# A change to a kernel

A Trainium2 kernel in raw Bass. Each change is traced through the code before it is run; then its result is given, and at the end why.

## The inputs

From the reference program:

~~~python
D_MODEL = 1024
BATCH = 1
SEQ = 256
DEPTH = 2
DIFF_HEADS = 4
DIFF_QK_DIM = 64
DIFF_V_DIM = 2 * DIFF_QK_DIM
DIFF_WIDTH = DIFF_HEADS * DIFF_V_DIM
MLA_HEADS = 8
MLA_NOPE_DIM = 64
MLA_ROPE_DIM = 32
MLA_V_DIM = 64
MLA_Q_RANK = 384
MLA_KV_RANK = 256
MLA_WIDTH = MLA_HEADS * MLA_V_DIM
MIX_WIDTH = DIFF_WIDTH + MLA_WIDTH
ROPE_THETA = 10000.0
IN_DQ = DIFF_HEADS * 2 * DIFF_QK_DIM
IN_DK = DIFF_HEADS * 2 * DIFF_QK_DIM
IN_DV = DIFF_WIDTH
IN_MQ = MLA_Q_RANK
IN_MKV = MLA_KV_RANK + MLA_ROPE_DIM
IN_WIDTH = IN_DQ + IN_DK + IN_DV + IN_MQ + IN_MKV
N_BUCKETS = 32
MAX_EXACT = 16
MAX_DISTANCE = 128
D_FF = 2816
N_EXPERTS = 8
TOP_K = 2
Q_BLOCK = 128
NORM_EPS = 1e-6
ADA_CHUNKS = 6
kernel_name = 'hybrid_diffattn_mla_moe_adaln'
~~~

The reference program's inputs, by name, type and shape:

~~~text
x: float32 [1, 256, 1024]
c: float32 [1, 1024]
positions: int32 [1, 256]
w_ada: float32 [2, 1024, 6144]
b_ada: float32 [2, 6144]
g_attn: float32 [2, 1024]
w_in: float32 [2, 1024, 2208]
diff_lambda: float32 [2, 4, 64]
diff_subln_g: float32 [2, 128]
rel_bias: float32 [32, 4]
mla_q_norm: float32 [2, 384]
w_uq: float32 [2, 384, 768]
mla_kv_norm: float32 [2, 256]
w_ukv: float32 [2, 256, 1024]
w_o: float32 [2, 1024, 1024]
g_ffn: float32 [2, 1024]
ffn_w1: float32 [1, 1024, 2816]
ffn_w3: float32 [1, 1024, 2816]
ffn_w2: float32 [1, 2816, 1024]
moe_router: float32 [1, 1024, 8]
moe_w1: float32 [1, 8, 1024, 2816]
moe_w3: float32 [1, 8, 1024, 2816]
moe_w2: float32 [1, 8, 2816, 1024]
g_final: float32 [1024]
~~~

## The kernel

This version passes the check below. Parts that the changes do not touch are left out, as marked.

~~~python
import math
from contextlib import ExitStack
import concourse.bass as bass
from concourse import mybir
F32 = mybir.dt.float32
F32R = mybir.dt.float32r
I32 = mybir.dt.int32
U32 = mybir.dt.uint32
ALU = mybir.AluOpType
ACT = mybir.ActivationFunctionType
AX = mybir.AxisListType
P = 128
D = 1024
SEQ = 256
TILES = SEQ // P
KC = D // P
DEPTH = 2
DIFF_HEADS = 4
MLA_HEADS = 8
QK = 64
ROPE = 32
HALF = ROPE // 2
MD = QK + ROPE
Q_RANK = 384
KV_RANK = 256
MKV = KV_RANK + ROPE
BUCKETS = 32
D_FF = 2816
FB = 256
BLOCKS = D_FF // FB
EXPERTS = 8
SLOTS = P
MAX_OVER = (2 * SEQ) // (SLOTS + 1)
MAX_PASS = EXPERTS + MAX_OVER
EPS = 1e-6
MASKED = -1e30
NB = 512
UNIT = 2048
RAW = 11
HIS = 3
THETA = 10000.0
LAM_INIT = [0.8 - 0.6 * math.exp(-0.3 * l) for l in range(DEPTH)]
THRESHOLDS = list(range(1, 17)) + [math.ceil(16 * 8 ** ((b - 16) / 16) - 1e-9) for b in range(17, BUCKETS)]
IN_GROUPS = [("mq", 1536, Q_RANK), ("mkv", 1920, MKV), ("dq", 0, 512), ("dk", 512, 512), ("dv", 1024, 512)]
def static_units():
    units = []
    def ada(l, g):
        units.extend((("ada", l, g, kh), UNIT, False) for kh in range(2))
# ... lines 49 to 52 left out
        for gi, (_, _, w) in enumerate(IN_GROUPS):
# ... lines 54 to 69 left out
def ffn_order():
    out = []
    for j in range(BLOCKS):
        out += [("A", j), ("B", j)] + ([("C", j - 1)] if j else [])
    return out + [("C", BLOCKS - 1)]
CONSTS = {}
# ... lines 76 to 79 left out
N_CONST = _at
COLS = {}
# ... lines 82 to 86 left out
N_COLS = _at
def build(nc, x_in, pos_in, pos_cols, consts_in, cols_in, b_ada, rel_bias, diff_lambda, g_final, w_static, w_moe, out):
    UN = static_units()
    N_STATIC = len(UN)
    unit_of = {name: n for n, (name, _, _) in enumerate(UN)}
    offset, at = [], 0
    for _, cols, _ in UN:
        offset.append(at)
        at += P * cols
    split_units = [n for n, u in enumerate(UN) if u[2]]
    split_of = {UN[n][0]: h for h, n in enumerate(split_units)}
    N_SPLIT = len(split_units)
    FFN = ffn_order()
    UPP = len(FFN)
    ffn_index = {name: r for r, name in enumerate(FFN)}
    assert UPP % RAW == 0 and UPP % HIS == 0
    with ExitStack() as ctx:
        top = [(nc.sbuf_base + 63) // 64 * 64]
        def at_offset(name, shape, dt, offset):
            return nc.alloc_sbuf_tensor_at(name, shape, dt, offset=offset).ap()
        def size(shape):
            n = 4
            for s in shape[1:]:
                n *= s
            return (n + 31) // 32 * 32
        def sb(name, shape, dt=F32):
            t = at_offset(name, shape, dt, top[0])
            top[0] += size(shape)
            return t
        raw_at = top[0]
        raw = sb("raw", [P, RAW, UNIT])
        w_lo = at_offset("w_lo", [P, RAW, UNIT], F32R, raw_at)
        w_hi = sb("w_hi", [P, HIS, UNIT], F32R)
        x = sb("x", [P, TILES, D])
        TH = sb("TH", [P, KC, SEQ], F32R)
        TL = sb("TL", [P, KC, SEQ], F32R)
# ... lines 123 to 127 left out
        cols = sb("cols", [P, N_COLS])
# ... lines 129 to 219 left out
        bank = [ctx.enter_context(nc.psum_tensor(f"bank{i}", [P, NB], F32)) for i in range(8)]
        bank = [b[:] for b in bank]
        ADA = bank[7]
        def const(name):
            return consts[:, CONSTS[name][0]:CONSTS[name][1]]
        def col(name):
            return cols[:, COLS[name][0]:COLS[name][1]]
# ... lines 227 to 232 left out
        def sem(name):
            return ctx.enter_context(nc.semaphore(name))
# ... lines 235 to 237 left out
        hi_ready, lo_ready, unit_done = sem("hi_ready"), sem("lo_ready"), sem("unit_done")
# ... lines 239 to 244 left out
        kn_done, acc_act, acc_dve = sem("kn_done"), sem("acc_act"), sem("acc_dve")
# ... lines 246 to 283 left out
        NS = len(steps)
        def n_keys(s):
            return P * (steps[s][2] + 1)
        def wait(eng, s, value):
            if not isinstance(value, int) or value > 0:
                eng.wait_ge(s, value)
        class Unit:
            def __init__(self, name, p=None):
                if p is None:
                    self.n = unit_of[name]
                    self.slot, self.cols = self.n % RAW, UN[self.n][1]
                    self.loaded = 16 * (self.n // RAW + 1)
                    self.done = self.n + 1
                    self.split = UN[self.n][2]
                    if self.split:
                        self.h = split_of[name]
                        self.hi_slot, self.ready = self.h % HIS, self.h + 1
                        self.hi_free = split_units[self.h - HIS] + 1 if self.h >= HIS else 0
                else:
                    r = name
                    n = N_STATIC + r
                    self.slot, self.cols, self.split = n % RAW, UNIT, True
                    self.loaded = p * (16 * UPP // RAW) + 16 * (n // RAW + 1)
                    self.done = p * UPP + (n + 1)
                    self.hi_slot = (N_SPLIT + r) % HIS
                    self.ready = p * UPP + (N_SPLIT + r + 1)
                    self.hi_free = p * UPP + (n + 1 - HIS)
        def act_hi(eng, u):
            eng.wait_ge(raw_loaded[u.slot], u.loaded)
            wait(eng, unit_done, u.hi_free)
            nc.scalar.activation(w_hi[:, u.hi_slot, 0:u.cols], raw[:, u.slot, 0:u.cols], ACT.Copy).then_inc(hi_ready, 1)
        def dve_lo(eng, u):
            eng.wait_ge(hi_ready, u.ready)
            nc.vector.tensor_tensor(w_lo[:, u.slot, 0:u.cols], raw[:, u.slot, 0:u.cols],
                                    w_hi[:, u.hi_slot, 0:u.cols].bitcast(F32), ALU.subtract).then_inc(lo_ready, 1)
        def split_unit(h):
            return Unit(UN[split_units[h]][0])
        def acc_last(group):
            kind, l, *n = group
            return Unit({"in": ("in", l, *n, 1), "uq": ("uq", l, *n), "v": ("ukv", l), "wo": ("wo", l, *n, 1)}[kind])
        H_WO = [split_of[("wo", l, 0, 0)] for l in range(DEPTH)]
        block = ctx.enter_context(nc.Block())
        @block.sync
        def _(sp):
            sp.dma_start(x[:], x_in.rearrange("o (t p) n -> p (o t) n", p=P)).then_inc(x_loaded, 16)
            for n, (name, c, _) in enumerate(UN):
                if name == ("A", 3):
                    sp.wait_ge(acc_dve, 2)
                    sp.dma_start(gate_a[:], b_ada[1:2, 2 * D:3 * D].broadcast_to([P, D])).then_inc(gate_a_row, 16)
                if name == ("wo", 1, 0, 0):
                    sp.wait_ge(ffn_added, 1)
                    sp.dma_start(gate_f[:], b_ada[1:2, 5 * D:6 * D].broadcast_to([P, D])).then_inc(gate_f_row, 16)
                wait(sp, unit_done, n - RAW + 1)
                sp.dma_start(raw[:, n % RAW, 0:c],
                             w_static[offset[n]:offset[n] + P * c].rearrange("(p c) -> p c", p=P)).then_inc(raw_loaded[n % RAW], 16)
            def expert_units(p, expert):
                for r in range(UPP):
                    n = N_STATIC + r
                    sp.wait_ge(unit_done, p * UPP + (n - RAW + 1))
                    sp.dma_start(raw[:, n % RAW, :], w_moe[bass.ds(expert, 1), r].rearrange("e p c -> p (e c)"))\
                        .then_inc(raw_loaded[n % RAW], 16)
            expert_units(0, 0)
            sp.wait_ge(tables, 1)
            n_pass = sp.value_load(pass_i[0:1, MAX_PASS + 1:MAX_PASS + 2], min_val=EXPERTS, max_val=MAX_PASS)
            with sp.Fori(1, n_pass) as p:
                expert = sp.value_load(pass_i[0:1, bass.ds(p, 1)], min_val=0, max_val=EXPERTS - 1)
                expert_units(p, expert)
            sp.wait_ge(acc_dve, 4)
            sp.dma_start(gate_a[:], g_final.unsqueeze(0).broadcast_to([P, D])).then_inc(gate_a_row, 16)
            for t in range(TILES):
                sp.wait_ge(final_ready, t + 1)
                sp.dma_start(out[0, t * P:(t + 1) * P, :], xn[:, t, :]).then_inc(stored, 16)
            sp.wait_ge(stored, 16 * TILES)
        @block.gpsimd
        def _(pool):
            nc.gpsimd.memset(neg_half[:], -0.5).then_inc(pool_step, 1)
            pool.wait_ge(pool_step, 1)
            done = 1
            for (kind, l), r in rms.items():
                parts = {"lat": [(0, 2, Q_RANK), (2, 4, KV_RANK)], "sub": [(0, 8, 2 * QK)]}.get(kind, [(0, 2, D)])
                pool.wait_ge(ssq_ready, r + 1)
                for a, b, width in parts:
                    nc.gpsimd.tensor_scalar(ms[:, r, a:b], ssq[:, r, a:b], 1.0 / width, EPS, ALU.mult, ALU.add).then_inc(pool_step, 1)
                    done += 1
                pool.wait_ge(pool_step, done)
                b = parts[-1][1]
                nc.gpsimd.tensor_tensor(rstd[:, r, 0:b], ms[:, r, 0:b], neg_half[:, 0:b], ALU.pow).then_inc(rstd_ready, 1)
        @block.scalar
        def _(act):
            act.dma_start(cols[:], cols_in).then_inc(small_loaded, 16)
            act.dma_start(consts[:], consts_in).then_inc(small_loaded, 16)
            act.dma_start(pos_i[:], pos_cols).then_inc(small_loaded, 16)
# ... lines 376 to 388 left out
            nc.scalar.activation(cos[:], ang_c[:], ACT.Sin).then_inc(trig, 1)
            def squares(event, parts):
                for i, (src, dst, c) in enumerate(parts):
                    ins = nc.scalar.activation(dst, src, ACT.Square, accum_out=ssq[:, rms[event], c:c + 1])
                ins.then_inc(ssq_ready, 1)
            def x_squares(event):
                squares(event, [(x[:, t, :], xn[:, t, :], t) for t in range(TILES)])
            def ada_partials(G):
                act.wait_ge(unit_done, Unit(("ada", *ada_groups[G], 1)).done)
                wait(act, ada_comb, G - 1)
                nc.scalar.activation(ada_p[:, G % 2, :], ADA, ACT.Copy).then_inc(ada_part, 1)
            def evac_split(fill, scale, shift):
                f, s = fill_of[fill], sfill_of[fill]
                act.wait_ge(filled, f + 1)
                wait(act, split_t, 2 * (s - 1))
                for i in range(len(scale)):
                    ins = nc.scalar.activation(h32[:, s % 2, i * SEQ:(i + 1) * SEQ], bank[4 + f % 3][:, i * SEQ:(i + 1) * SEQ],
                                               ACT.Identity, bias=shift[i] if shift else 0.0, scale=scale[i])
                ins.then_inc(evacuated, 1)
            def evac_copy(fill, dst, rows=P):
                f = fill_of[fill]
                act.wait_ge(filled, f + 1)
                nc.scalar.activation(dst, bank[4 + f % 3][0:rows, :], ACT.Copy).then_inc(evacuated, 1)
            def evac_h(kind, l):
                k = 2 * l + (kind == "f")
                base = 24 if kind == "f" else 0
                act.wait_ge(mod_ready, k + 1)
                for i in range(4):
                    c = [2 * i, 2 * i + 1]
                    evac_split((kind, l, i), [mod_a[:, k, j:j + 1] for j in c], [mod[:, l, base + j:base + j + 1] for j in c])
            def evac_acc(group, dst0, dst1, width, view=None):
                q = acc_of[group]
                if group[0] == "kn":
                    act.wait_ge(kn_done, group[1] + 1)
                else:
                    act.wait_ge(unit_done, acc_last(group).done)
                for t, dst in ((0, dst0), (1, dst1)):
                    src = bank[2 * (q % 2) + t][:, 0:width]
                    ins = nc.scalar.activation(dst, view(src) if view else src, ACT.Copy)
                ins.then_inc(acc_act, 1)
            def attention(l):
                def copy_pT(s):
                    S = NS * l + s
                    act.wait_ge(pT_filled, S + 1)
                    wait(act, pv_done, S - 1)
                    w = 2 * n_keys(s)
                    nc.scalar.activation(pT[s % 2][:, 0:w], bank[3 + s % 2][:, 0:w], ACT.Copy).then_inc(pT_ready, 1)
                first = 4 if l == 0 else 22
                n_ada = 8 if l == 0 else 2
                for s in range(NS + 1):
                    S = NS * l + s
                    if s >= 2 and s % 2 == 0 and s // 2 <= n_ada:
                        ada_partials(first + s // 2 - 1)
                    if s < NS:
                        act.wait_ge(soft, 2 * (S + 1))
                        n = n_keys(s)
                        for hh in range(2):
                            nc.scalar.activation(probs[:, s % 3, hh, 0:n], probs[:, s % 3, hh, 0:n], ACT.Exp,
                                                 bias=neg_max[:, s, hh:hh + 1], accum_out=psum_p[:, s, hh:hh + 1]).then_inc(exped, 1)
                    if s:
                        copy_pT(s - 1)
# ... lines 450 to 505 left out
            def silu_part(j, tiles, up, base_s):
                act.wait_ge(unit_done, up.done)
                wait(act, act_done, base_s + tiles * j)
                for t in range(tiles):
                    b = bank[4 + t] if tiles == 2 else bank[2 + j % 2]
                    nc.scalar.activation(silu[:, t, :], b[:, 0:FB], ACT.Silu).then_inc(silu_done, 1)
            def aT_hi_part(j, tiles, base_h):
                act.wait_ge(aT_filled, base_h + (j + 1))
                b = bank[6 if tiles == 2 else 4]
                w = 2 * P * tiles
                nc.scalar.activation(aT[tiles][0][:, j % 2, 0:w], b[:, 0:w], ACT.Copy).then_inc(aT_hi_ready, 1)
            layer_attention(0)
            h0 = split_of[("A", 0)]
# ... lines 519 to 533 left out
            def evac_gathered(base):
                for b in range(2):
                    act.wait_ge(gathered, base * 2 + (b + 1))
                    if b == 0:
                        wait(act, xg_split, base * 2)
                    for c in range(4 * b, 4 * b + 4):
                        ins = nc.scalar.activation(xg32[:, c, :], bank[5 + b][:, (c % 4) * P:(c % 4 + 1) * P], ACT.Identity,
                                                   bias=mod[:, 1, 24 + c:25 + c], scale=mod_a[:, 3, c:c + 1])
                    ins.then_inc(xg_evac, 1)
# ... lines 543 to 575 left out
        def _(dve):
            steps_done = [0]
            def link(ins):
                steps_done[0] += 1
                ins.then_inc(dve_step, 1)
                dve.wait_ge(dve_step, steps_done[0])
            def mark(ins):
                steps_done[0] += 1
                ins.then_inc(dve_step, 1)
                return steps_done[0]
# ... lines 586 to 624 left out
            def bias_steps():
                for b in range(BUCKETS - 1):
                    wait(dve, dve_step, last_far[b % 2])
                    link(nc.vector.tensor_scalar(far[:, b % 2, :], dist[:], float(THRESHOLDS[b]), None, ALU.is_ge))
                    for h in range(DIFF_HEADS):
                        dve.wait_ge(dve_step, last_bias[h])
                        last_bias[h] = mark(nc.vector.scalar_tensor_tensor(
                            bias[:, h, :], far[:, b % 2, :], rb_step[:, b, h:h + 1], bias[:, h, :], ALU.mult, ALU.add))
                    last_far[b % 2] = last_bias[-1]
                    yield
            bias_work = bias_steps()
            def bias_more(n):
                for _ in range(n):
                    next(bias_work, None)
# ... lines 639 to 653 left out
            def normalise_x(event):
                r = rms[event]
                dve.wait_ge(rstd_ready, r + 1)
                for t in range(TILES):
                    ins = nc.vector.tensor_scalar(xn[:, t, :], x[:, t, :], rstd[:, r, t:t + 1], None, ALU.mult)
                ins.then_inc(xn_ready, 1)
            def split_fill(fill, chunk, n):
                f, s = fill_of[fill], sfill_of[fill]
                dve.wait_ge(evacuated, f + 1)
                src = h32[:, s % 2, 0:n * SEQ]
                hi = TH[:, chunk:chunk + n, :].rearrange("p c t -> p (c t)")
                lo = TL[:, chunk:chunk + n, :].rearrange("p c t -> p (c t)")
                nc.vector.tensor_copy(hi, src).then_inc(split_t, 1)
                dve.wait_ge(split_t, 2 * s + 1)
                nc.vector.tensor_tensor(lo, src, hi.bitcast(F32), ALU.subtract).then_inc(split_t, 1)
# ... lines 669 to 673 left out
                def part(i):
                    v = rot[:, i, 0:n]
                    if len(shape) == 4:
                        return v.rearrange("p (t h i) -> p t h i", t=shape[1], h=shape[2])
                    return v.rearrange("p (t i) -> p t i", t=shape[1])
# ... lines 679 to 683 left out
            def attention(l):
                kinds = {}
                def take_o(s):
                    S = NS * l + s
                    kind, hp, t, m = steps[s]
                    b = bank[5 + s % 2]
                    dve.wait_ge(recip, S + 1)
                    if kind == "diff" and m == 1:
                        link(nc.vector.tensor_scalar(rec_lam[:, s, :], rec[:, s, :], neg_lam[:, l:l + 1], None, ALU.mult))
                    dve.wait_ge(pv_done, S + 1)
                    if kind == "mla":
                        dst = o[:, t, NB + hp * P:NB + (hp + 1) * P].rearrange("p (a d) -> p a d", a=2)
                        nc.vector.tensor_tensor(dst, b[:, 0:P].rearrange("p (a d) -> p a d", a=2),
                                                rec[:, s, :].unsqueeze(2).to_broadcast([P, 2, QK]), ALU.mult).then_inc(o_ready, 1)
                    elif m == 0:
                        dst = o[:, t, hp * 2 * P:(hp + 1) * 2 * P].rearrange("p (a d) -> p a d", a=2)
                        nc.vector.tensor_tensor(dst, b[:, 0:2 * P].rearrange("p (a d) -> p a d", a=2),
                                                rec[:, s, :].unsqueeze(2).to_broadcast([P, 2, P]), ALU.mult).then_inc(o_ready, 1)
                    else:
                        dve.wait_ge(o_ready, S)
                        for hh in range(2):
                            dst = o[:, t, (2 * hp + hh) * P:(2 * hp + hh + 1) * P]
                            ins = nc.vector.scalar_tensor_tensor(dst, b[:, hh * P:(hh + 1) * P], rec_lam[:, s, hh:hh + 1], dst, ALU.mult, ALU.add)
                        ins.then_inc(o_ready, 1)
                first = 4 if l == 0 else 22
                n_ada = 8 if l == 0 else 2
                for s in range(NS + 2):
                    S = NS * l + s
                    if s < NS:
                        kind, hp, t, m = steps[s]
                        n = n_keys(s)
                        b = bank[s % 3].rearrange("p (a k) -> p a k", a=2)[:, :, 0:n]
                        at = 0 if t == 0 else P
                        if kind == "diff":
                            add, scale = bias[:, 2 * hp:2 * hp + 2, at:at + n], QK ** -0.5
                        else:
                            add, scale = const("mask")[:, at:at + n].unsqueeze(1).to_broadcast([P, 2, n]), MD ** -0.5
                        dve.wait_ge(scored, S + 1)
                        if s >= 3:
                            dve.wait_ge(pT_filled, S - 2)
                        w = probs[:, s % 3, :, 0:n]
                        nc.vector.scalar_tensor_tensor(w, b, scale, add, ALU.mult, ALU.add).then_inc(soft, 1)
                        dve.wait_ge(soft, 2 * S + 1)
                        nc.vector.tensor_reduce(neg_max[:, s, :], w, AX.X, ALU.max, negate=True).then_inc(soft, 1)
                    if 1 <= s <= NS:
                        dve.wait_ge(exped, 2 * S)
                        nc.vector.reciprocal(rec[:, s - 1, :], psum_p[:, s - 1, :]).then_inc(recip, 1)
                    if s >= 2 and s % 2 == 0 and s // 2 <= n_ada:
                        ada_take(first + s // 2 - 1)
                    if s >= 2:
                        take_o(s - 2)
            def layer_attention(l):
# ... lines 736 to 786 left out
                for nh in range(2):
                    q = acc_of[("wo", l, nh)]
                    if nh == 1:
                        for i in range(2):
                            dve_lo(dve, split_unit(H_WO[l] + 4 + i) if l == 0 else Unit(i, 0))
                    dve.wait_ge(unit_done, acc_last(("wo", l, nh)).done)
                    cs = slice(nh * NB, (nh + 1) * NB)
                    wait(dve, acc_dve, 2 * l + nh)
                    gated_add(gate_a, [(2 * (q % 2) + t, t, cs) for t in range(TILES)]).then_inc(acc_dve, 1)
                if l == 0:
                    dve_lo(dve, split_unit(H_WO[l] + 6))
                normalise_x(("f", l))
                for i in range(4):
                    split_fill(("f", l, i), 2 * i, 2)
            def gated_add(gate, parts):
                scaled, added = [], []
                wait(dve, dve_step, steps_done[0])
                for i in range(len(parts) + 1):
                    if i < len(parts):
# ... lines 806 to 816 left out
            def act_part(j, tiles, base_s):
                for t in range(tiles):
                    dve.wait_ge(silu_done, base_s + (tiles * j + t + 1))
                    if t == 0:
                        wait(dve, aT_filled, (base_s if isinstance(base_s, int) else base_s - BLOCKS) + j)
                    b = bank[4 + t] if tiles == 2 else bank[2 + j % 2]
                    nc.vector.tensor_tensor(act_f[:, t, :], b[:, FB:2 * FB], silu[:, t, :], ALU.mult).then_inc(act_done, 1)
            def aT_lo_part(j, tiles, base_h):
                dve.wait_ge(aT_hi_ready, base_h + (j + 1))
                b = bank[6 if tiles == 2 else 4]
                w = 2 * P * tiles
                nc.vector.tensor_tensor(aT[tiles][1][:, j % 2, 0:w], b[:, 0:w], aT[tiles][0][:, j % 2, 0:w].bitcast(F32), ALU.subtract).then_inc(aT_lo_ready, 1)
            layer_attention(0)
            h0 = split_of[("A", 0)]
# ... lines 831 to 840 left out
            aT_lo_part(BLOCKS - 1, 2, 0)
            dve.wait_ge(unit_done, Unit(("C", BLOCKS - 1)).done)
            gated_add(gate_f, [(b, b // 2, slice((b % 2) * NB, (b % 2 + 1) * NB)) for b in range(4)]).then_inc(ffn_added, 1)
            layer_attention(1)
            dve.wait_ge(xn_ready, 8)
# ... lines 846 to 849 left out
            link(nc.vector.tensor_copy(router_hi[:], col("router")))
            nc.vector.tensor_tensor(router_lo[:], col("router"), router_hi[:].bitcast(F32), ALU.subtract).then_inc(xn_split, 1)
            dve.wait_ge(routed, 1)
            link(nc.vector.tensor_copy(rl[:].rearrange("p t e -> p (t e)"), bank[7][:, 0:TILES * EXPERTS]))
# ... lines 854 to 875 left out
            def build_slots(p):
                for t in range(TILES):
                    ins = nc.vector.tensor_scalar(slot_of[:, t, :], iota, pos_t[:, t, bass.ds(p, 1)], sel_t[:, t, bass.ds(p, 1)],
                                                  ALU.is_equal, ALU.mult)
                ins.then_inc(slots_built, 1)
# ... lines 881 to 891 left out
                def pick(dst, src):
                    link(nc.vector.tensor_tensor_reduce(out=junk8[:], in0=over_hot[:, i, :], in1=src, scale=1.0, scalar=0.0,
                                                        op0=ALU.mult, op1=ALU.add, accum_out=dst))
# ... lines 895 to 902 left out
            def split_gathered(base):
                dve.wait_ge(xg_evac, base * 2 + 2)
                nc.vector.tensor_copy(xg_hi[:], xg32[:]).then_inc(xg_split, 1)
                dve.wait_ge(xg_split, base * 2 + 1)
                nc.vector.tensor_tensor(xg_lo[:], xg32[:], xg_hi[:].bitcast(F32), ALU.subtract).then_inc(xg_split, 1)
            split_gathered(0)
            dve.wait_ge(tables, 1)
            n_pass = dve.value_load(pass_i[0:1, MAX_PASS + 1:MAX_PASS + 2], min_val=EXPERTS, max_val=MAX_PASS)
            with dve.Fori(0, n_pass) as p:
# ... lines 912 to 932 left out
                for b in range(2):
                    dve.wait_ge(y_hi_ready, p * 2 + (b + 1))
                    cs = slice(b * NB, (b + 1) * NB)
                    nc.vector.tensor_tensor(y_lo[:, cs], bank[b], y_hi[:, cs].bitcast(F32), ALU.subtract).then_inc(y_lo_ready, 1)
                for i in range(4):
                    t, cs = i // 2, slice((i % 2) * NB, (i % 2 + 1) * NB)
# ... lines 939 to 944 left out
                nc.vector.tensor_tensor(x[:, t, :], x[:, t, :], moe_out[:, t, :], ALU.add).then_inc(moe_in_x, 1)
            r = rms[("final", 1)]
            dve.wait_ge(rstd_ready, r + 1)
            dve.wait_ge(gate_a_row, 48)
            for t in range(TILES):
                nc.vector.scalar_tensor_tensor(xn[:, t, :], x[:, t, :], rstd[:, r, t:t + 1], gate_a[:], ALU.mult, ALU.mult).then_inc(final_ready, 1)
        @block.tensor
        def _(pe):
            def products(dst, first, last, hi, lo, u, cs):
                wh, wl = w_hi[:, u.hi_slot, cs], w_lo[:, u.slot, cs]
                nc.tensor.matmul(dst, hi, wh, start=first, stop=False)
                nc.tensor.matmul(dst, hi, wl, start=False, stop=False)
                return nc.tensor.matmul(dst, lo, wh, start=False, stop=last)
            def chunk(c, t):
                ts = slice(t * P, (t + 1) * P)
                return TH[:, c, ts], TL[:, c, ts]
            def ada_unit(G, kh):
                l, g = ada_groups[G]
                u = Unit(("ada", l, g, kh))
                pe.wait_ge(raw_loaded[u.slot], u.loaded)
                if kh == 0:
                    wait(pe, ada_used, G)
                for k in range(4):
                    ins = nc.tensor.matmul(ADA[32 * k:32 * k + 32, :], cond_rep[:, 4 * kh + k, :], raw[:, u.slot, k * NB:(k + 1) * NB],
                                           start=(kh == 0), stop=(kh == 1), tile_position=(0, 32 * k))
                ins.then_inc(unit_done, 1)
            def ada_combine(G):
                l, g = ada_groups[G]
                pe.wait_ge(ada_part, G + 1)
                if g in (4, 5, 10, 11):
                    ins = nc.tensor.matmul(ADA, const("selrow"), ada_p[:, G % 2, :], start=True, stop=True)
                else:
                    for c in range(4):
                        ins = nc.tensor.matmul(ADA[:, c:c + 1], ada_p[:, G % 2, c * P:(c + 1) * P], const("selrow")[:, 0:1], start=True, stop=True)
                ins.then_inc(ada_comb, 1)
            def fill(name, blocks, need=None):
                f = fill_of[name]
                wait(pe, evacuated, f - 2)
                for i, (src, rows) in enumerate(blocks):
                    ins = nc.tensor.transpose(bank[4 + f % 3][0:rows, i * P:(i + 1) * P], src, ident)
                ins.then_inc(filled, 1)
            def fill_tokens(kind, l, src, chunks):
                for i in range((chunks + 1) // 2):
                    cs = [c for c in (2 * i, 2 * i + 1) if c < chunks]
                    fill((kind, l, i), [(src(t, c), P) for c in cs for t in range(TILES)])
            def acc_group(group, units, chunks_of, width, col_of=None):
                q = acc_of[group]
                if q >= 2:
                    s, v = acc_free[q - 2]
                    pe.wait_ge(s, v)
                for i, u in enumerate(units):
                    pe.wait_ge(lo_ready, u.ready)
                    cks = chunks_of[i]
                    for k, c in enumerate(cks):
                        for t in range(TILES):
                            hi, lo = chunk(c, t)
                            off = col_of(k) if col_of else k * width
                            ins = products(bank[2 * (q % 2) + t][:, 0:width], i == 0 and k == 0, i == len(units) - 1 and k == len(cks) - 1,
                                           hi, lo, u, slice(off, off + width))
                    yield i, ins
            def run_group(group, units, chunks_of, width):
                for i, ins in acc_group(group, units, chunks_of, width):
                    ins.then_inc(unit_done, 1)
            def attention(l):
                def score(s):
                    S = NS * l + s
                    kind, hp, t, m = steps[s]
                    n = n_keys(s)
                    if s >= 3:
                        pe.wait_ge(soft, 2 * (S - 3) + 1)
                    for hh in range(2):
                        dst = bank[s % 3][:, hh * SEQ:hh * SEQ + n]
                        if kind == "diff":
                            rows = slice(QK * m, QK * (m + 1))
                            q_, k_ = dT[rows, 0, hp, :], dT[rows, 1, hp, :]
                        else:
                            q_, k_ = mT[0:MD, 0, hp, :], mT[0:MD, 1, hp, :]
                        ins = nc.tensor.matmul(dst, q_[:, hh * SEQ + t * P:hh * SEQ + (t + 1) * P], k_[:, hh * SEQ:hh * SEQ + n],
                                               start=True, stop=True)
                    ins.then_inc(scored, 1)
                def transpose_probs(s):
                    S = NS * l + s
                    pe.wait_ge(exped, 2 * (S + 1))
                    if s >= 2:
                        pe.wait_ge(pT_ready, S - 1)
                    kb = n_keys(s) // P
                    for hh in range(2):
                        for k in range(kb):
                            i = hh * kb + k
                            ins = nc.tensor.transpose(bank[3 + s % 2][:, i * P:(i + 1) * P], probs[:, s % 3, hh, k * P:(k + 1) * P], ident)
                    ins.then_inc(pT_filled, 1)
                def values(s):
                    S = NS * l + s
                    kind, hp, t, m = steps[s]
                    pe.wait_ge(pT_ready, S + 1)
                    if s >= 2:
                        pe.wait_ge(o_ready, S - 1)
                    kb = n_keys(s) // P
                    dvw = P if kind == "diff" else QK
                    v = dv if kind == "diff" else vm
                    for hh in range(2):
                        h = 2 * hp + hh
                        for k in range(kb):
                            i = hh * kb + k
                            ins = nc.tensor.matmul(bank[5 + s % 2][:, hh * dvw:(hh + 1) * dvw], pT[s % 2][:, i * P:(i + 1) * P],
                                                   v[:, k, h * dvw:(h + 1) * dvw], start=(k == 0), stop=(k == kb - 1))
                    ins.then_inc(pv_done, 1)
                first = 4 if l == 0 else 22
                n_ada = 8 if l == 0 else 2
                pe.wait_ge(acc_act, acc_free[acc_of[("v", l)]][1])
                pe.wait_ge(evacuated, fill_of[("mT", l, 1, 3)] + 1)
                for s in range(NS + 2):
                    if s < NS:
                        score(s)
                    if s >= 2 and s % 2 == 0 and s // 2 <= n_ada:
                        ada_combine(first + s // 2 - 1)
                    if 1 <= s <= NS:
                        transpose_probs(s - 1)
                    if s >= 2:
                        values(s - 2)
                    if s < 2 * n_ada:
                        G = first + s // 2
                        ada_unit(G, s % 2)
            def layer_attention(l):
# ... lines 1069 to 1078 left out
                    for hp in range(2):
                        fill(("dT", l, qk, hp), [(src[:, t, (2 * hp + hh) * P:(2 * hp + hh + 1) * P], P) for hh in range(2) for t in range(TILES)])
                pe.wait_ge(split_t, 2 * (sfill_of[("ckv", l, 0)] + 1))
                for u in range(2):
                    run_group(("uq", l, u), [Unit(("uq", l, u))], [range(3)], 384)
                u = Unit(("ukv", l))
                for n, name in enumerate(("kn", "v")):
                    q = acc_of[(name, l)]
                    pe.wait_ge(*acc_free[q - 2])
                    pe.wait_ge(lo_ready, u.ready)
                    for k in range(2):
                        for t in range(TILES):
                            hi, lo = chunk(4 + k, t)
                            off = k * D + n * NB
                            ins = products(bank[2 * (q % 2) + t], k == 0, k == 1, hi, lo, u, slice(off, off + NB))
                    ins.then_inc(kn_done if n == 0 else unit_done, 1)
                pe.wait_ge(roped, l + 1)
                for qk in range(2):
                    for hp in range(4):
                        def src(t, h):
                            return qfull[:, t, h * MD:(h + 1) * MD] if qk == 0 else kfull[:, t, h, :]
                        fill(("mT", l, qk, hp), [(src(t, 2 * hp + hh), MD) for hh in range(2) for t in range(TILES)])
                attention(l)
                pe.wait_ge(o_ready, NS * (l + 1))
                pe.wait_ge(xn_ready, rms[("sub", l)] + 1)
                fill_tokens("o", l, lambda t, c: o[:, t, c * P:(c + 1) * P], KC)
                pe.wait_ge(split_t, 2 * (sfill_of[("o", l, 3)] + 1))
                for nh in range(2):
                    run_group(("wo", l, nh), [Unit(("wo", l, nh, kh)) for kh in range(2)], [range(4), range(4, 8)], NB)
                pe.wait_ge(xn_ready, rms[("f", l)] + 1)
                fill_tokens("f", l, lambda t, c: xn[:, t, c * P:(c + 1) * P], KC)
                pe.wait_ge(split_t, 2 * (sfill_of[("f", l, 3)] + 1))
            def up_half(j, kh, tiles, u, stationary, base_s):
                pe.wait_ge(lo_ready, u.ready)
                if kh == 0:
                    wait(pe, act_done, base_s + (2 * j if tiles == 2 else j - 1))
                for k in range(4):
                    for t in range(tiles):
                        hi, lo = stationary(4 * kh + k, t)
                        b = bank[4 + t] if tiles == 2 else bank[2 + j % 2]
                        ins = products(b, kh == 0 and k == 0, kh == 1 and k == 3, hi, lo, u, slice(k * NB, (k + 1) * NB))
                ins.then_inc(unit_done, 1)
            def transpose_act(j, tiles, base_s, base_h):
                pe.wait_ge(act_done, base_s + tiles * (j + 1))
                wait(pe, aT_lo_ready, base_h + j)
                b = bank[6 if tiles == 2 else 4]
                for c in range(2):
                    for t in range(tiles):
                        i = c * tiles + t
                        ins = nc.tensor.transpose(b[:, i * P:(i + 1) * P], act_f[:, t, c * P:(c + 1) * P], ident)
                ins.then_inc(aT_filled, 1)
            def down(j, tiles, u, base_h):
                pe.wait_ge(aT_lo_ready, base_h + (j + 1))
                pe.wait_ge(lo_ready, u.ready)
                for c in range(2):
                    for t in range(tiles):
                        i = c * tiles + t
                        hi, lo = aT[tiles][0][:, j % 2, i * P:(i + 1) * P], aT[tiles][1][:, j % 2, i * P:(i + 1) * P]
                        for half in range(2):
                            ins = products(bank[2 * t + half], j == 0 and c == 0, j == BLOCKS - 1 and c == 1, hi, lo, u,
                                           slice(c * D + half * NB, c * D + (half + 1) * NB))
                ins.then_inc(unit_done, 1)
            pe.wait_ge(cond_ready, 1)
            for G in range(4):
                for kh in range(2):
                    ada_unit(G, kh)
                ada_combine(G)
            layer_attention(0)
            pe.wait_ge(acc_dve, 2)
            for j in range(BLOCKS):
                up_half(j, 0, 2, Unit(("A", j)), chunk, 0)
# ... lines 1150 to 1174 left out
            nc.tensor.matmul(bank[7][:, 0:8], const("before"), sel[0], start=True, stop=True)
            nc.tensor.matmul(bank[7][:, 8:16], const("before"), sel[1], start=True, stop=False)
            nc.tensor.matmul(bank[7][:, 8:16], ones[:], sel[0], start=False, stop=True)
            nc.tensor.matmul(bank[7][:, 16:24], ones[:], sel[0], start=True, stop=False)
            nc.tensor.matmul(bank[7][:, 16:24], ones[:], sel[1], start=False, stop=True).then_inc(placed_ps, 1)
            def gather(base):
                pe.wait_ge(slots_built, base + 1)
                for b in range(2):
                    for c in range(4 * b, 4 * b + 4):
                        dst = bank[5 + b][:, (c % 4) * P:(c % 4 + 1) * P]
                        n = 0
                        for t in range(TILES):
                            for part in (xn_hi, xn_lo):
                                ins = nc.tensor.matmul(dst, part[:, t, c * P:(c + 1) * P], slot_of[:, t, :], start=(n == 0), stop=(n == 3))
                                n += 1
                    ins.then_inc(gathered, 1)
            def slots_chunk(c, t):
                return xg_hi[:, c, :], xg_lo[:, c, :]
# ... lines 1193 to 1195 left out
            with pe.Fori(0, n_pass) as p:
# ... lines 1197 to 1218 left out
                for i in range(4):
                    t, cs = i // 2, slice((i % 2) * NB, (i % 2 + 1) * NB)
                    nc.tensor.matmul(bank[4 + i], token_of[:, t * P:(t + 1) * P], y_hi[:, cs], start=True, stop=False)
                    nc.tensor.matmul(bank[4 + i], token_of[:, t * P:(t + 1) * P], y_lo[:, cs], start=False, stop=True).then_inc(scattered, 1)
                pe.wait_ge(moe_added, p * 4 + 4)
def _chunks(w, width):
    k, n = w.shape
    return w.reshape(k // P, P, n).transpose(1, 0, 2).reshape(P, -1)
def _ffn_units(w1, w3, w2, np):
    out = []
    for kind, j in ffn_order():
        if kind == "C":
            out.append(_chunks(w2[j * FB:(j + 1) * FB], D))
        else:
            rows = slice(0, D // 2) if kind == "A" else slice(D // 2, D)
            cs = slice(j * FB, (j + 1) * FB)
            out.append(_chunks(np.concatenate([w1[rows, cs], w3[rows, cs]], axis=1), NB))
    return out
# ... lines 1237 to 1240 left out
    parts = []
    for name, _, _ in static_units():
# ... lines 1243 to 1263 left out
    def columns(v):
        return v.reshape(-1, P).T
    cols = np.concatenate([columns(f["g_attn"]), columns(f["g_ffn"]), columns(f["b_ada"]), columns(f["mla_q_norm"]),
                           columns(f["mla_kv_norm"]), columns(f["diff_subln_g"]), columns(f["c"]),
                           _chunks(f["moe_router"][0], EXPERTS)], axis=1)
# ... lines 1269 to 1283 left out
def kernel(**inputs):
# ... lines 1285 to 1290 left out
    for name, a in _pack({k: _np.asarray(v) for k, v in inputs.items()}, _np).items():
        arrays[f"in_{name}"] = a
        args.append(nc.dram_tensor(f"in_{name}", a.shape, _mybir.dt.from_np(a.dtype), kind="ExternalInput").ap())
    out = nc.dram_tensor("out", (1, SEQ, D), F32, kind="ExternalOutput").ap()
# ... lines 1295 to 1297 left out
~~~

## The check

Each version is built for the chip and then run in the instruction-level simulator with its race detector on. The run must end, and the outputs must be finite and agree with the reference within bounds. A version can fail by a data race, a semaphore race, a deadlock, NaN or inf, wrong values, a read of memory that it has not written, or a refusal by the build. The simulator fills memory that was never written with NaN and refuses most reads of bytes that still belong to an earlier tile.

## Change 1, to the kernel above

~~~diff
--- before.py
+++ after.py
@@ -96,6 +96,10 @@
     split_units = [n for n, u in enumerate(UN) if u[2]]
     split_of = {UN[n][0]: h for h, n in enumerate(split_units)}
     N_SPLIT = len(split_units)
+    done_of, at = [], 0
+    for _, _, split in UN:
+        at += 2 if split else 1
+        done_of.append(at)
     FFN = ffn_order()
     UPP = len(FFN)
     ffn_index = {name: r for r, name in enumerate(FFN)}
@@ -293,29 +297,37 @@
                     self.n = unit_of[name]
                     self.slot, self.cols = self.n % RAW, UN[self.n][1]
                     self.loaded = 16 * (self.n // RAW + 1)
-                    self.done = self.n + 1
-                    self.split = UN[self.n][2]
-                    if self.split:
-                        self.h = split_of[name]
-                        self.hi_slot, self.ready = self.h % HIS, self.h + 1
-                        self.hi_free = split_units[self.h - HIS] + 1 if self.h >= HIS else 0
+                    self.done = done_of[self.n]
+                    if UN[self.n][2]:
+                        h = split_of[name]
+                        self.hi_slot = h % HIS
+                        self.part_done = (self.done - 1, self.done)
+                        self.ready = (2 * h + 1, 2 * h + 2)
+                        before = done_of[split_units[h - HIS]] if h >= HIS else 0
+                        self.hi_free = (before - 1, before)
                 else:
                     r = name
                     n = N_STATIC + r
-                    self.slot, self.cols, self.split = n % RAW, UNIT, True
+                    self.slot, self.cols = n % RAW, UNIT
                     self.loaded = p * (16 * UPP // RAW) + 16 * (n // RAW + 1)
-                    self.done = p * UPP + (n + 1)
-                    self.hi_slot = (N_SPLIT + r) % HIS
-                    self.ready = p * UPP + (N_SPLIT + r + 1)
-                    self.hi_free = p * UPP + (n + 1 - HIS)
+                    self.done = p * (2 * UPP) + (done_of[-1] + 2 * (r + 1))
+                    self.part_done = (self.done - 1, self.done)
+                    h = N_SPLIT + r
+                    self.hi_slot = h % HIS
+                    self.ready = (p * (2 * UPP) + (2 * h + 1), p * (2 * UPP) + (2 * h + 2))
+                    self.hi_free = (self.done - 2 * HIS - 1, self.done - 2 * HIS)
+                cut = 2 * self.cols // 3 if self.cols == 3 * 384 else self.cols // 2
+                self.part_cols = (slice(0, cut), slice(cut, self.cols))
         def act_hi(eng, u):
             eng.wait_ge(raw_loaded[u.slot], u.loaded)
-            wait(eng, unit_done, u.hi_free)
-            nc.scalar.activation(w_hi[:, u.hi_slot, 0:u.cols], raw[:, u.slot, 0:u.cols], ACT.Copy).then_inc(hi_ready, 1)
+            for part, cs in enumerate(u.part_cols):
+                wait(eng, unit_done, u.hi_free[part])
+                nc.scalar.activation(w_hi[:, u.hi_slot, cs], raw[:, u.slot, cs], ACT.Copy).then_inc(hi_ready, 1)
         def dve_lo(eng, u):
-            eng.wait_ge(hi_ready, u.ready)
-            nc.vector.tensor_tensor(w_lo[:, u.slot, 0:u.cols], raw[:, u.slot, 0:u.cols],
-                                    w_hi[:, u.hi_slot, 0:u.cols].bitcast(F32), ALU.subtract).then_inc(lo_ready, 1)
+            for part, cs in enumerate(u.part_cols):
+                eng.wait_ge(hi_ready, u.ready[part])
+                nc.vector.tensor_tensor(w_lo[:, u.slot, cs], raw[:, u.slot, cs],
+                                        w_hi[:, u.hi_slot, cs].bitcast(F32), ALU.subtract).then_inc(lo_ready, 1)
         def split_unit(h):
             return Unit(UN[split_units[h]][0])
         def acc_last(group):
@@ -333,13 +345,17 @@
                 if name == ("wo", 1, 0, 0):
                     sp.wait_ge(ffn_added, 1)
                     sp.dma_start(gate_f[:], b_ada[1:2, 5 * D:6 * D].broadcast_to([P, D])).then_inc(gate_f_row, 16)
-                wait(sp, unit_done, n - RAW + 1)
+                if n >= RAW:
+                    sp.wait_ge(unit_done, done_of[n - RAW])
                 sp.dma_start(raw[:, n % RAW, 0:c],
                              w_static[offset[n]:offset[n] + P * c].rearrange("(p c) -> p c", p=P)).then_inc(raw_loaded[n % RAW], 16)
             def expert_units(p, expert):
                 for r in range(UPP):
                     n = N_STATIC + r
-                    sp.wait_ge(unit_done, p * UPP + (n - RAW + 1))
+                    if r >= RAW:
+                        sp.wait_ge(unit_done, Unit(r - RAW, p).done)
+                    else:
+                        sp.wait_ge(unit_done, p * (2 * UPP) + (done_of[-1] + 2 * (r + 1 - RAW)))
                     sp.dma_start(raw[:, n % RAW, :], w_moe[bass.ds(expert, 1), r].rearrange("e p c -> p (e c)"))\
                         .then_inc(raw_loaded[n % RAW], 16)
             expert_units(0, 0)
@@ -987,24 +1003,22 @@
                 for i in range((chunks + 1) // 2):
                     cs = [c for c in (2 * i, 2 * i + 1) if c < chunks]
                     fill((kind, l, i), [(src(t, c), P) for c in cs for t in range(TILES)])
-            def acc_group(group, units, chunks_of, width, col_of=None):
+            def run_group(group, units, chunks_of, width):
                 q = acc_of[group]
                 if q >= 2:
                     s, v = acc_free[q - 2]
                     pe.wait_ge(s, v)
                 for i, u in enumerate(units):
-                    pe.wait_ge(lo_ready, u.ready)
                     cks = chunks_of[i]
                     for k, c in enumerate(cks):
+                        if k in (0, 2):
+                            pe.wait_ge(lo_ready, u.ready[k // 2])
                         for t in range(TILES):
                             hi, lo = chunk(c, t)
-                            off = col_of(k) if col_of else k * width
                             ins = products(bank[2 * (q % 2) + t][:, 0:width], i == 0 and k == 0, i == len(units) - 1 and k == len(cks) - 1,
-                                           hi, lo, u, slice(off, off + width))
-                    yield i, ins
-            def run_group(group, units, chunks_of, width):
-                for i, ins in acc_group(group, units, chunks_of, width):
-                    ins.then_inc(unit_done, 1)
+                                           hi, lo, u, slice(k * width, (k + 1) * width))
+                        if k in (1, len(cks) - 1):
+                            ins.then_inc(unit_done, 1)
             def attention(l):
                 def score(s):
                     S = NS * l + s
@@ -1085,13 +1099,16 @@
                 for n, name in enumerate(("kn", "v")):
                     q = acc_of[(name, l)]
                     pe.wait_ge(*acc_free[q - 2])
-                    pe.wait_ge(lo_ready, u.ready)
                     for k in range(2):
+                        pe.wait_ge(lo_ready, u.ready[k])
                         for t in range(TILES):
                             hi, lo = chunk(4 + k, t)
                             off = k * D + n * NB
                             ins = products(bank[2 * (q % 2) + t], k == 0, k == 1, hi, lo, u, slice(off, off + NB))
-                    ins.then_inc(kn_done if n == 0 else unit_done, 1)
+                        if n == 1:
+                            ins.then_inc(unit_done, 1)
+                    if n == 0:
+                        ins.then_inc(kn_done, 1)
                 pe.wait_ge(roped, l + 1)
                 for qk in range(2):
                     for hp in range(4):
@@ -1109,15 +1126,17 @@
                 fill_tokens("f", l, lambda t, c: xn[:, t, c * P:(c + 1) * P], KC)
                 pe.wait_ge(split_t, 2 * (sfill_of[("f", l, 3)] + 1))
             def up_half(j, kh, tiles, u, stationary, base_s):
-                pe.wait_ge(lo_ready, u.ready)
                 if kh == 0:
                     wait(pe, act_done, base_s + (2 * j if tiles == 2 else j - 1))
                 for k in range(4):
+                    if k in (0, 2):
+                        pe.wait_ge(lo_ready, u.ready[k // 2])
                     for t in range(tiles):
                         hi, lo = stationary(4 * kh + k, t)
                         b = bank[4 + t] if tiles == 2 else bank[2 + j % 2]
                         ins = products(b, kh == 0 and k == 0, kh == 1 and k == 3, hi, lo, u, slice(k * NB, (k + 1) * NB))
-                ins.then_inc(unit_done, 1)
+                    if k in (1, 3):
+                        ins.then_inc(unit_done, 1)
             def transpose_act(j, tiles, base_s, base_h):
                 pe.wait_ge(act_done, base_s + tiles * (j + 1))
                 wait(pe, aT_lo_ready, base_h + j)
@@ -1129,15 +1148,15 @@
                 ins.then_inc(aT_filled, 1)
             def down(j, tiles, u, base_h):
                 pe.wait_ge(aT_lo_ready, base_h + (j + 1))
-                pe.wait_ge(lo_ready, u.ready)
                 for c in range(2):
+                    pe.wait_ge(lo_ready, u.ready[c])
                     for t in range(tiles):
                         i = c * tiles + t
                         hi, lo = aT[tiles][0][:, j % 2, i * P:(i + 1) * P], aT[tiles][1][:, j % 2, i * P:(i + 1) * P]
                         for half in range(2):
                             ins = products(bank[2 * t + half], j == 0 and c == 0, j == BLOCKS - 1 and c == 1, hi, lo, u,
                                            slice(c * D + half * NB, c * D + (half + 1) * NB))
-                ins.then_inc(unit_done, 1)
+                    ins.then_inc(unit_done, 1)
             pe.wait_ge(cond_ready, 1)
             for G in range(4):
                 for kh in range(2):
~~~

### Trace

1. The diff, hunk by hunk.
 - `done_of`: a cumulative list, 2 per split unit and 1 per ada unit. `at` is reused after the offsets are built.
 - `Unit`: `done`, `part_done`, `ready` and `hi_free` become two-part counts on `unit_done`, `hi_ready` and `lo_ready`. `part_cols` uses `cut`.
 - `act_hi` and `dve_lo`: two instructions per unit over `w_hi`, `raw` and `w_lo`.
 - SP: the static wait uses `done_of[n - RAW]`. The expert wait has a branch at `r >= RAW`.
 - `run_group`: waits at k 0 and 2, increments at k 1 and last.
 - `ukv`: waits per k, and `unit_done` per k at n == 1.
 - `up_half` and `down`: the same halves.

2. `done_of` and its counts. An ada unit raises `unit_done` once in `ada_unit`. For an `in` or `wo` unit of four chunks, the increments fall at k = 1 and k = 3, which is two. A `uq` unit has `range(3)`, so they fall at k = 1 and k = 2, also two. `ukv` gives k = 0 and k = 1 at n == 1. `up_half` gives k = 1 and 3, and `down` gives c = 0 and 1. All agree with `at += 2 if split else 1`. Only PE raises `unit_done`, and the Trainium skill's TensorE page says matmuls complete in program order, so a count names a definite matmul. `offset` is complete before `at` is reset, so the reuse does no harm.

3. `ready`. Each `act_hi` raises `hi_ready` twice and each `dve_lo` raises `lo_ready` twice, so unit h gives 2h+1 and 2h+2. For pass p, `p * (2 * UPP) + 2h + 1` with UPP = 33 adds 66 per pass, which matches. `dve_lo` part 0 writes `w_lo[0:cut]` in the memory of `raw`, while `act_hi` part 1 reads `raw[cut:cols]`. These are disjoint, and `hi_ready` covers the first part.

4. Do the matmul reads fit `part_cols`? `A`, `B`, `wo` and `dq` have 2048 columns and cut 1024, with k = 0, 1 reading 0:1024. `mq` is 4 * 384 = 1536, cut 768, with k = 0, 1 reading 0:768. `uq` is 1152, cut 768, with k = 0, 1 reading 0:768. `mkv` is 4 * 288 = 1152, which also meets `self.cols == 3 * 384`, so its cut is 768. Its k = 0, 1 read 0:576, inside part 0; k = 2 reads 576:864 after the wait on part 1. Every read is covered by a wait. Operands and dtypes are unchanged, so legality is too.

5. Is the release by halves sound when neighbours in a `w_hi` slot have different widths? Split order begins mq0 (0), mq1 (1), mkv0 (2), mkv1 (3), dq0 (4), dq1 (5). With HIS = 3, mkv1 follows mq0: its part 0 writes 0:768, and mq0's k = 2 starts at 768, which is disjoint. dq0 follows mq1 in slot 1: part 0 writes 0:1024 after `hi_free[0] = before - 1`, that is after mq1's k = 1. mq1's k = 2 reads 768:1152 of the slot, so 768:1024 is common. dq1 follows mkv0, whose k = 2, 3 read 576:1152 against 0:1024. wo00 follows uq0, whose k = 2 reads 768:1152. The count before - 1 does not cover these reads. An intervening `evac_acc` on ACT, which waits for `acc_last(group).done`, could order some of them. The ACT part of `layer_attention` is left out, so this stays probable and not certain.

6. SP static wait: `done_of[n - RAW]` is the full release of the unit that held the slot. For n = 11 that is `done_of[0]`; for the last unit it is `done_of[N_STATIC - 12]`. The old wait for n = 10 was 0, so `if n >= RAW` is equivalent. Clean.

7. SP expert wait, p = 0, r = 0. The line is `p * (2 * UPP) + (done_of[-1] + 2 * (r + 1 - RAW))`, so with T = `done_of[-1]` it is T - 20. That formula takes the last ten static units to be split. Are they? PE consumes them in unit order, since the old `done` was `n + 1`. In layer 1 PE runs uq0, uq1, then ukv, then `attention(1)` with `first = 22`, `n_ada = 2`, which calls `ada_unit` for s = 0..3, then four wo units. Going back from the end, the full releases are:
 - wo: T, T-2, T-4, T-6
 - ada: T-8, T-9, T-10, T-11
 - ukv: T-12
 - uq1: T-14
 - uq0: T-16
 - the unit before uq0: T-18, and the one before that T-20.
 The body of `static_units` is partly left out, but the old consumption counts fix this order.

8. Which slot does r = 0 load? `n = N_STATIC`, and `n % RAW` equals `(N_STATIC - 11) % RAW`. Eleven back from the end are 4 wo, 4 ada, ukv, uq1 and uq0, so it is uq0's slot. It needs T-16 and waits for T-20. Does an earlier SP wait raise the bound? The last static load waits `done_of[N_STATIC - 12]` = T-18. `expert_units(0, 0)` follows at once, and the `ffn_added` wait is earlier still. So SP may issue the expert DMA at T-18, while uq0 has its last two increments (T-17 and T-16) ahead.

9. What is touched? The DMA writes `raw[:, slot, :]`, all 2048 columns. `w_lo` is the same memory, and uq0's `products` read `w_lo[:, u.slot, cs]` for columns 0:1152. At T-18 not one of uq0's unit matmuls need have run; even `act_hi` or `dve_lo` may still be reading the slot. Nothing orders the DMA with those reads. The next trips:
 - r = 1: waits T-18, needs T-14 for uq1.
 - r = 2: waits T-16, needs T-12 for ukv.
 - r = 3: waits T-14, needs T-11, an ada unit that PE reads straight from `raw`.
 - r = 5: waits T-10, needs T-9.
 - r = 6: waits T-8, needs T-8, correct.
 - r = 10: waits T, correct.
 So r = 0..5 are early.

10. The other trips. r = 11 at p = 0 uses `Unit(0, 0).done` = T+2, correct. At p = 1, r = 0 waits 66 + T - 20 = T+46; pass 0's r = 22 is done at T + 2 * 23 = T+46, correct. `hi_free` for r = 0 is `done - 6` = T-4, the full release of the wo unit three back; all three predecessors there are split, so it holds.

11. Could this show as a semaphore race first? `raw_loaded` of that slot now has two loads without a consumer's wait between, so a uq0 wait could in principle mix increments. The overlapping access to `raw`/`w_lo` is the more direct fault. No wait gained a value that is never reached, so a hang is not indicated.

12. Weighing. The early expert load in step 9 is unordered on every schedule and follows from printed lines. The half-slot overlaps of step 5 are a second possible fault of the same kind, met earlier if the hidden ACT order permits. Both forecast a data race on SBUF; damaged weights would be the consequence behind it.

Verdict before the run: it fails with a data race (chance of passing: 3 in 100).

### Result

The version failed with a data race.

~~~text
RaceCondition: Single-core race (core 0)
WRITE(w_hi_51) without proper synchronization with prior op READ(w_hi_51) which is DVE instruction #100, but this WRITE is only synchronized with DVE instructions through #99.
Prior Instruction I-2383 : DVE TensorTensor wait:S[hi_ready]>=6 out=[dt.float32r@w_lo_50_set+21248:[[22528, 128], [1, 384]]] in=[dt.float32@raw_49_set+21248:[[22528, 128], [1, 384]], dt.float32@w_hi_51_set+4864:[[6144, 128], [1, 384]]] op=AluOpType.subtract  update:S[lo_ready]++1
Current Instruction I-851 : ACT Activation wait:S[unit_done]>=13 out=[dt.float32r@w_hi_51_set+4096:[[6144, 128], [1, 1024]]] in=[dt.float32@raw_49_set+4096:[[22528, 128], [1, 1024]], 0, 1, 0] func=ActivationFunctionType.Copy  update:S[hi_ready]++1
~~~

## Trying a fix

Step 5 found this fault. `dq1` (h = 5) writes 0:1024 of slot 2 after `unit_done` 13; `mkv0` (`hi_ready` 6) has DVE's second part reading 768:1152, released only at 14. A narrower predecessor needs full release; step 9's expert wait needs `done_of` as well.

~~~diff
--- before.py
+++ after.py
@@ -305,5 +305,6 @@
                         self.ready = (2 * h + 1, 2 * h + 2)
                         before = done_of[split_units[h - HIS]] if h >= HIS else 0
-                        self.hi_free = (before - 1, before)
+                        covers = h < HIS or UN[split_units[h - HIS]][1] >= self.cols
+                        self.hi_free = (before - 1 if covers else before, before)
                 else:
                     r = name
@@ -355,4 +356,6 @@
                     if r >= RAW:
                         sp.wait_ge(unit_done, Unit(r - RAW, p).done)
+                    elif isinstance(p, int):
+                        sp.wait_ge(unit_done, done_of[n - RAW])
                     else:
                         sp.wait_ge(unit_done, p * (2 * UPP) + (done_of[-1] + 2 * (r + 1 - RAW)))
~~~

Only a predecessor at least as wide is released by halves; `mkv1` after `mq0` still fits at 768. `dq0`, `dq1`, `dk0` and the first two `wo` units wait for the full count, as in the passing kernel, so no hang should follow. The pass-0 expert loads take exact releases, and later passes keep their formula. The remaining risk is a hidden line that counts `unit_done`, `hi_ready` or `lo_ready` by whole units. Chance of passing: 86 in 100.

The patched version passed the check.

The run confirms the width test in `hi_free` together with the pass-0 branch of `expert_units`; no run tested the second alone, and the patched version was not run on a chip. The patch cures the overlap. It gives up the early half release for `dq0`, `dq1`, `dk0` and the first two `wo` units of each layer, and keeps it elsewhere. The width test is enough for this order of units, whose body in `static_units` is partly left out, but it is not a general rule: an `mkv` unit's k = 2 reads from column 576, below its cut of 768, so a successor of the same width would pass the test and still overwrite columns 576:768 too early. In the order of step 5 only wider units follow an `mkv` unit in its slot. The forecast's risk of hidden whole-unit counts did not appear.

## Why change 1 failed

The case turns on a release count that covers every reader of the columns to be written. In `run_group`, PE raises a unit's first half count after waiting only for `lo_ready` of part 0, so it orders nothing about DVE's subtract of part 1. The original kernel waited for the whole earlier unit, whose last matmul follows the whole subtract. A chip could be harmed: the Trainium skill's overview page calls unsynchronised access a real hazard.

The trace in hindsight. The forecast of a data race was right, but the fault ranked first is not the reported one. Step 5 decided it. It named the units and the short count `before - 1`, but looked at PE's reads, where the message names DVE's. It left the fault "probable and not certain" because ACT lines of `layer_attention` are left out; the result settles that no such order covers this pair.

Steps 7 to 9, the expert load at T-20 where T-16 is needed, recount correctly and rest partly on the left-out body of `static_units`. The first run stopped at the other race, and the patched version mends both, so no run shows the expert load failing alone.

To carry over. When a slot's release is split into halves, compare the columns each half writes with the columns the earlier unit's later half is still read in, by every reading engine, the subtract as well as the matmuls.
